# A change to a kernel

A Trainium2 kernel in raw Bass. Each change is traced through the code before it is run; then its result is given, and at the end why.

## The inputs

From the reference program:

~~~python
D_MODEL = 1024
BATCH = 1
SEQ = 256
DEPTH = 2
CHUNK = 64
N_MEM = 256
ROPE_THETA = 10000.0
LN_EPS = 1e-5
POOL_GROUPS = 4
POOL_GROUP_DIM = 128
POOL_WINDOWS = (2, 4, 8, 16)
POOL_WIDTH = POOL_GROUPS * POOL_GROUP_DIM
ATT_HEADS = 8
ATT_HEAD_DIM = 64
ATT_WIDTH = ATT_HEADS * ATT_HEAD_DIM
IDX_HEADS = 8
IDX_HEAD_DIM = 64
TOPK_MAX = 256
Q_BLOCK = 128
MEM_HEADS = 4
MEM_HEAD_DIM = 128
MEM_WIDTH = MEM_HEADS * MEM_HEAD_DIM
N_BRANCH = 3
BRANCH_WIDTH = 512
IN_WIDTHS = (POOL_WIDTH, ATT_WIDTH, ATT_WIDTH, ATT_WIDTH, IDX_HEADS * IDX_HEAD_DIM,
             IDX_HEAD_DIM, IDX_HEADS, MEM_WIDTH, N_BRANCH * D_MODEL)
D_IN = sum(IN_WIDTHS)
N_EXPERTS = 16
N_GROUPS = 4
EXPERTS_PER_GROUP = N_EXPERTS // N_GROUPS
TOP_K_EXPERTS = 2
GROUP_SCORE_TOPK = 2
D_EXPERT = 512
MOE_BLOCK = 128
DN_ALPHA = (2 * DEPTH) ** 0.25
DN_BETA = (8 * DEPTH) ** -0.25
HEAD_DIM = 64
MIX_WIDTH = D_MODEL
N_HEADS_TOTAL = MIX_WIDTH // HEAD_DIM
SWA_HEADS = N_HEADS_TOTAL // 2
WINDOW = 128
def setup_inputs(seed=0):
    out = dict(first_inputs(seed))
    for name, value in second_inputs(seed + 1).items():
        if name != "x":
            out[name + "_2"] = value
    return out
def setup_inputs(seed=0):
    import zlib
    import numpy as np
    out = dict(_drawn_inputs(seed))
    spreads = {}
    factors = {'b_in': 2.811,
     'pool_scale': 5.107,
     'norm1_2': 3.345,
     'swa_q_norm_2': 8.0,
     'swa_k_norm_2': 8.0,
     'swa_sinks_2': 8.0,
     'fox_q_norm_2': 8.0,
     'fox_k_norm_2': 8.0,
     'mlstm_i_bias_2': 64.0,
     'mlstm_out_norm_2': 7.484}
    for name, (base, spread) in spreads.items():
        noise = np.random.default_rng([zlib.crc32(name.encode()), seed]).standard_normal(out[name].shape)
        drawn = base * np.exp(spread * noise) if base else spread * noise
        out[name] = __import__('jax').numpy.asarray(drawn.astype(out[name].dtype))
    for name, factor in factors.items():
        out[name] = (out[name] * factor).astype(out[name].dtype)
    return out
~~~

## The kernel

This version passes the check below. Parts that the changes do not touch are left out, as marked.

~~~python
import numpy as np
from contextlib import ExitStack
import concourse.bass as bass
from concourse import mybir
F32 = mybir.dt.float32
F32R = mybir.dt.float32r
I32 = mybir.dt.int32
ALU = mybir.AluOpType
ACT = mybir.ActivationFunctionType
AX = mybir.AxisListType
P = 128
S = 256
TB = S // P
D = 1024
# ... lines 15 to 17 left out
N_MEM = 256
BANK = 512
POOL_GROUPS = 4
POOL_WINDOWS = (2, 4, 8, 16)
HD = 64
# ... lines 23 to 25 left out
MEM_HEADS = 4
# ... lines 27 to 30 left out
N_EXPERTS, N_GROUPS, PER_GROUP, D_EXPERT = 16, 4, 4, 512
SLOTS = 64
PAIRS = N_EXPERTS // 2
DN_ALPHA = (2 * DEPTH) ** 0.25
LN_EPS = 1e-5
SWA_HEADS, SWA_KV, FOX_HEADS, MLSTM_HEADS = 8, 2, 4, 4
# ... lines 37 to 90 left out
    def wait_ge(self, sem, value):
        if self.passed.get(sem.name, 0) < value:
            self.engine.wait_ge(sem, value)
            self.passed[sem.name] = value
class Signal:
    def __init__(self, sem, per_layer, before=0):
        self.sem, self.per_layer, self.before = sem, per_layer, before
    def at(self, l, i=0):
        return self.sem, self.before + l * self.per_layer + i + 1
    def last(self, l):
        return self.sem, self.before + (l + 1) * self.per_layer
class Steps:
    def __init__(self, lane, sem):
        self.lane, self.sem, self.count = lane, sem, 0
# ... lines 105 to 111 left out
        self.first, self.count, self.full = first, count, full
        self.freed, self.fills, self.turn, self.place = {}, [0] * count, -1, {}
    def take(self, key, freed_by, at=None):
# ... lines 115 to 121 left out
    def of(self, key):
        return self.place[key]
# ... lines 124 to 156 left out
        at = self.pieces[self.started].position
# ... lines 158 to 173 left out
    _, _, (r0, r1), (c0, c1) = piece
    return P, (r1 - r0) // P, c1 - c0
def weight_plan(first_layers, second_layers):
    plan = []
    for l in range(first_layers):
        for cut in Z_CUTS:
# ... lines 180 to 188 left out
        for a in (0, BANK):
            plan += [(w, True) for w in halves("w_out", (l,), (0, D), (a, a + BANK), "rows")]
        for pair in range(PAIRS + 1):
            if pair < PAIRS:
                for w in ("w1", "w3"):
                    both = [halves(w, (l, 2 * pair + j), (0, D), (0, D_EXPERT), "rows") for j in range(2)]
                    plan += [(both[j][half], False) for half in range(2) for j in range(2)]
            if pair:
                both = [halves("w2", (l, 2 * pair - 2 + j), (0, D_EXPERT), (0, D), "cols") for j in range(2)]
                plan += [(both[j][half], False) for half in range(2) for j in range(2)]
    for l in range(second_layers):
        for cut in Z2_CUTS:
            plan += [(w, True) for w in halves("w_in_2", (l,), (0, D), cut, "rows")]
        for a in (0, BANK):
            plan += [(w, False) for w in halves("w_out_2", (l,), (0, D), (a, a + BANK), "rows")]
        for j in range(0, D_FF + BANK, BANK):
            if j < D_FF:
                plan += [(w, True) for w in halves("w_ff1_2", (l,), (0, D), (j, j + BANK), "cols")]
            if j:
                plan += [(w, True) for w in halves("w_ff2_2", (l,), (j - BANK, j), (0, D), "cols")]
    return plan
def packed_places(plan):
    places, at = {}, 0
# ... lines 212 to 220 left out
def build_program(nc, t, out, first_layers=DEPTH, second_layers=DEPTH):
    with ExitStack() as ctx:
        def sb(name, *shape, dt=F32):
            return ctx.enter_context(nc.sbuf_tensor(name + "_sb", [P, *shape], dt))
# ... lines 225 to 227 left out
        def two_faced(name, *shape):
            width = int(np.prod(shape))
            tile = sb(name, *shape)
            rounded_face[tile.name] = nc.alloc_sbuf_tensor_at(name + "_rounded", [P, *shape], F32R,
                                                              offset=nc.sbuf_base - 4 * width)
            return tile
        def rounded(ap):
            return bass.AP(tensor=rounded_face[ap.tensor.name], offset=ap.offset, ap=ap.ap)
        def reread(ap):
            return rounded(ap).bitcast(F32)
        consts = sb("consts", CONST_WIDTH)
# ... lines 239 to 245 stand in the diff
        cut = [0]
        def part(*shape, rows=P):
            width = int(np.prod(shape))
            cut[0] += width
            assert cut[0] <= REGION
            return shaped(region[0:rows, cut[0] - width:cut[0]], *shape)
        def shaped(flat, *shape):
            return flat if len(shape) == 1 else flat.rearrange(
                "p (a b) -> p a b" if len(shape) == 2 else "p (a b c) -> p a b c", **dict(zip("abc", shape)))
# ... lines 255 to 258 left out
        bias_row = region[0:1, cut[0]:cut[0] + C_MQ]
        probs = part(8, S)
        mem_probs = part(MEM_HEADS, S)
# ... lines 262 to 264 left out
        mqT = part(MEM_HEADS, S)
# ... lines 266 to 268 left out
        mem_rows = shaped(region[:, TB * C_MQ + 4 * TB * 5 * HD:TB * C_MQ + 4 * TB * 5 * HD + TB * D], TB, D)
        memT = mergedT
        band = shaped(region[:, band_at:band_at + POOL_GROUPS * TB * S], POOL_GROUPS, TB, S)
        pool_w = shaped(region[:, band_at + POOL_GROUPS * TB * S:band_at + POOL_GROUPS * TB * S + BANK], POOL_GROUPS, P)
        norm_at = band_at + 8 * S
        norm_rows = shaped(region[:, norm_at:norm_at + 2 * D], 2, D)
        def z_probsT(h, n):
            return shaped(z[:, h // 4, C_Q + h % 4 * S:C_Q + (h % 4 + n) * S], n, S)
        cut[0] = 0
        sel = part(TB, N_EXPERTS, SLOTS)
        selT = [part(TB, P) for _ in range(2)]
        tokensT = [part(KC, 4 * SLOTS) for _ in range(2)]
        opened = [part(D_EXPERT) for _ in range(2)]
# ... lines 282 to 293 stand in the diff
        swa = dict(turned=part(TB, 10 * HD), probs=part(8, S), probsT=part(8, S), qT=part(4, S), kT=part(2, S))
        swa["scratch"] = shaped(swa["probsT"].rearrange("p h k -> p (h k)")[:, 0:TB * 10 * HD], TB, 10 * HD)
        fox = dict(turned=part(TB, 8 * HD), scratch=part(TB, 4 * HD), qT=part(2, S), kT=part(2, S),
                   probs=xT[0][:, 0:4, :], probsT=xT[0][:, 4:8, :])
        mls = dict(turned=part(TB, 4 * HD), scratch=part(TB, 8 * HD), qT=part(2, S), kT=part(2, S),
                   probs=xT[1][:, 0:4, :], probsT=xT[1][:, 4:8, :])
        squares = shaped(region[:, 0:TB * D], TB, D)
        hiddenT = [[shaped(region[:, (2 * i + k) * 4 * S + TB * D:(2 * i + k + 1) * 4 * S + TB * D], 4, S) for k in range(2)]
                   for i in range(2)]
        small = sb("small", SMALL)
        penalty = sb("penalty", TB, S)
        over = sb("over", 1, dt=I32)[0:1, :]
        bias_cols = sb("bias_cols", DEPTH, (D_IN - C_MQ) // P)
        pool_scale = sb("pool_scale", DEPTH, POOL_GROUPS)
        router_w = two_faced("router_w", KC, N_EXPERTS)
        router_parts = [two_faced("router_hi", KC, N_EXPERTS), router_w]
        router_b = sb("router_b", N_EXPERTS)
        rms_cols = sb("rms_cols", DEPTH, 2, KC)
        head_gain = sb("head_gain", DEPTH, 4, HD)
        mlstm_gain = sb("mlstm_gain", DEPTH, MLSTM_HEADS * HD)
        sinks = sb("sinks", DEPTH, SWA_HEADS)
        gate_bias = sb("gate_bias", DEPTH, 12)
        positions = sb("positions", TB, dt=I32)
        pos_cos = sb("pos_cos", TB, HALF)
        pos_sin = sb("pos_sin", TB, HALF)
        psum = ctx.enter_context(nc.psum_tensor("psum", [P, 8, BANK], F32))
        def const(name):
            at, width = CONST_AT[name]
            return consts[:, at:at + width]
        ident = const("ident")
        upto = const("upto").rearrange("p (b t) -> p b t", b=TB)
        reach_of = {n: const(n).rearrange("p (b t) -> p b t", b=TB) for n in ("dsa_reach", "swa_reach", "causal")}
        small_at, stats = [0], {}
        def row_of(r, rows):
            return ident[0:rows, r:r + 1].to_broadcast([rows, P])
        def stat(key, *shape):
            if key not in stats:
# ... lines 331 to 333 left out
                stats[key] = shaped(small[:, small_at[0] - width:small_at[0]], *shape)
# ... lines 335 to 338 left out
        dense, loose = Banks(0, 4, bank_full[0:4]), Banks(4, 4, bank_full[4:8])
        held = psum[:, 0:4, :].rearrange("p (b h) n -> p b (h n)", b=TB)
        weights_used, used_count = sem("weights_used"), [0]
        plan = weight_plan(first_layers, second_layers)
        places = packed_places([piece for piece, _ in plan])
# ... lines 344 to 348 left out
        def signal(name, per_layer):
            return Signal(sem(name), per_layer)
# ... lines 351 to 354 left out
        bias_in, mem_in, band_in, norm_in = (signal(n, 1) for n in ("bias_in", "mem_in", "band_in", "norm_in"))
        def landed(s, l, loads):
            return s.sem, 16 * loads * (l + 1)
        xT_hi, xT_lo, x_normed, x_added = (signal(n, c) for n, c in (("xT_hi", 8), ("xT_lo", 8), ("x_normed", 4), ("x_added", 8)))
        ln_aggregated, ln_rooted, ln_shifted, ln_centred = (
            signal(n, c) for n, c in (("ln_aggregated", 2), ("ln_rooted", 2), ("ln_shifted", 2), ("ln_centred", 4)))
        z_made = signal("z_made", 2 * len(Z_CUTS))
        angle_ranged, angle_made, router_hi_made, router_lo_made = (
            signal(n, c) for n, c in (("angle_ranged", 4), ("angle_made", 4), ("router_hi", 1), ("router_lo", 1)))
        iq_roped, iqT_made, ik_roped, ikT_made = (
            signal(n, c) for n, c in (("iq_roped", 2), ("iqT_made", 2), ("ik_roped", 2), ("ikT_made", 1)))
        memT_made, mk_made, mv_made, mq_made = (
            signal(n, c) for n, c in (("memT_made", 4), ("mk_made", 4), ("mv_made_sinks_exped", 2), ("mq_made", 4)))
        related, scored = signal("related", 16), signal("scored", 16)
        differ_made, pooled = signal("differ_made", 4), signal("pooled", 4)
        q_roped, qT_made = signal("q_roped", 4), signal("qT_made", 4)
        dsa_scored, dsa_lowered, dsa_exped, dsa_shared, dsa_turned, dsa_out = (
            signal(n, c) for n, c in (("scores_masked", 16), ("tops_lowered", 2), ("rows_exped", 16), ("rows_shared", 2),
                                      ("probs_turned", 6), ("values_out", 8)))
        mem_scored, mem_lowered, mem_exped, mem_shared, mem_turned, mem_out = (
            signal(n, c) for n, c in (("scores_copied", 8), ("side_tops_lowered", 2), ("side_rows_exped", 8), ("side_rows_shared", 2),
                                      ("side_probs_turned", 4), ("side_values_out", 8)))
        gate_opened, weighed, merged = signal("gate_opened", 24), signal("weighed", 24), signal("merged", 16)
# ... lines 378 to 383 stand in the diff
            signal(n, c) for n, c in (("spread", 8), ("rowsT_made", 8), ("gated", 16), ("slot_gated", 2), ("most_made", 1),
                                      ("top_made", 1), ("over_known", 1)))
        r_hi, r_lo, squared, rms_rooted, rms_shared = (
            signal(n, c) for n, c in (("r_hi", 16), ("r_lo", 16), ("squared", 4), ("rms_rooted", 2), ("rms_shared", 2)))
        z2_made = signal("z2_made", 2 * len(Z2_CUTS))
        swa_summed, swa_rooted, swa_roped, swa_qk_made = (
            signal(n, c) for n, c in (("swa_summed", 4), ("swa_rooted", 4), ("swa_roped", 2), ("swa_qk_made", 3)))
# ... lines 391 to 393 left out
        sink_lowered = signal("sink_lowered", 2)
        decay_low, decay_logged, logs_made, sums_made, keys_added, key_rows_made = (
            signal(n, 1) for n in ("decay_low", "decay_logged", "logs_made", "sums_made", "keys_added", "key_rows_made"))
        fox_summed, fox_rooted, fox_normed, fox_qk_made = (
            signal(n, c) for n, c in (("fox_summed", 4), ("fox_rooted", 4), ("fox_normed", 4), ("fox_qk_made", 2)))
# ... lines 399 to 401 left out
        mls_qk_made, mls_open, mls_gated, mls_lowered, mls_weighed, mls_floored, mls_scored, mls_turned = (
            signal(n, c) for n, c in (("mls_qk_made", 2), ("mls_open", 2), ("mls_gated", 8), ("mls_lowered", 2),
                                      ("mls_weighed", 8), ("mls_floored", 2), ("mls_scored", 8), ("mls_turned", 3)))
        mls_valued, mls_summed, mls_rooted, mls_opened, mls_y = (
            signal(n, c) for n, c in (("mls_valued", 2), ("mls_summed", 2), ("mls_rooted", 2), ("mls_opened", 2), ("mls_y", 1)))
        relued, relu_squared, hidden_hi, hidden_lo = (
            signal(n, 32) for n in ("relued", "relu_squared", "hidden_hi", "hidden_lo"))
        res_added, ff_added = signal("res_added", 4), signal("ff_added", 4)
        cos2 = const("rope_cos").rearrange("p (b d) -> p b d", b=TB)
        sin2 = const("rope_sin").rearrange("p (b d) -> p b d", b=TB)
        routed = sb("routed", 2, TB, N_EXPERTS)
        gates_w, slots = routed[:, 0, :, :], routed[:, 1, :, :]
        slot_gate = sb("slot_gate", PAIRS)
        decay_sums = sb("decay_sums", TB, 8)
        key_rows = upT[0][0:8, :]
        flat_sel = sel.rearrange("p b e s -> p b (e s)")
        def matmul(dst, lhsT, rhs, first, last):
            return nc.tensor.matmul(dst, lhsT, rhs, start=first, stop=last, skip_group_check=True)
        def product(dst, lhsT, rhs, first, last):
            if len(lhsT) == 2 and len(rhs) == 2:
                (p, dp), (q, dq) = ([rounded(o) for o in both] for both in (lhsT, rhs))
# ... lines 423 to 425 left out
            lhsT, rhs = ([reread(o) for o in both] if len(both) == 2 else both for both in (lhsT, rhs))
# ... lines 427 to 498 left out
        def pe_held(l, name, lhs, ready):
            for half in range(2):
                pieces = [ring.next() for _ in range(2)]
                for part_, piece in enumerate(pieces):
                    for b in range(TB):
                        key = (name, l, half, b)
                        if part_ == 0:
                            _, free, full = dense.take(key, x_added.at(l, half * 2 + b) if name == "mixed" else res_added.at(l, half * 2 + b),
# ... lines 507 to 572 left out
        def pe_mem_scores(l, b):
            for h in range(MEM_HEADS):
# ... lines 575 to 578 left out
                matmul(psum[:, i, 0:N_MEM], mqT[:, h, b * P:(b + 1) * P], mkT[:, h, :], True, True).then_inc(full, 1)
# ... lines 580 to 606 left out
        def tensor_mix(l):
# ... lines 608 to 663 left out
            pe_turn_probs(("mem_probs", l, 1), mem_probs, MEM_HEADS, TB, [mem_turned.at(l, 2 + n) for n in range(2)], mem_shared.at(l, 1))
# ... lines 665 to 679 left out
        def tensor_route(l):
            E = N_EXPERTS
            pe_turn_x(l, 1, [x_normed.at(l, b) for b in range(TB)])
# ... lines 683 to 686 left out
            for c in range(KC):
                last = product(psum[0:E, i, 0:S], [w[:, c, :] for w in router_parts], [o[:, c, :] for o in xT], c == 0, c == KC - 1)
# ... lines 689 to 692 left out
            for b in range(TB):
                last = nc.tensor.transpose(psum[:, i, b * E:(b + 1) * E], late_gatesT[:, b * P:(b + 1) * P], ident[0:E, 0:E])
# ... lines 695 to 698 left out
            mask = stat("mask", TB, E)
            for b in range(TB):
                for sb_ in range(b + 1):
                    last = matmul(psum[:, i, b * E:(b + 1) * E], upto[:, sb_, b * P:(b + 1) * P], mask[:, sb_, :], sb_ == 0, sb_ == b)
            last.then_inc(full, 1)
        def pe_dispatch(l, quarter):
            for c in range(0, KC, 2):
# ... lines 706 to 716 stand in the diff
            for name, freed_by in (("w1", sig_read.at(l, pair)), ("w3", rows_made.at(l, pair))):
                i, free, full = loose.take((name, l, pair), freed_by)
                for half in range(2):
                    pieces = [ring.next() for _ in range(2)]
                    pe.wait_ge(*free)
# ... lines 722 to 724 left out
                    for c in range(KC // 2):
                        for j in range(2):
                            at, k = (2 * (pair % 2) + j) * SLOTS, half * KC // 2 + c
                            last = matmul(psum[j * SLOTS:(j + 1) * SLOTS, i, :], src[:, k, at:at + SLOTS],
# ... lines 729 to 732 left out
                            ring.release(piece, loose.of((name, l, pair))[1])
                    else:
                        used(last, *pieces)
        def pe_experts_down(l, pair):
            rows, rowsT = hidden_rows[pair % 2], expertT[pair % 2]
# ... lines 738 to 744 stand in the diff
            pe.wait_ge(*free)
            for f in range(4):
                last = nc.tensor.transpose(psum[:, i, f * P:(f + 1) * P], rows[:, f * P:(f + 1) * P], ident)
            last.then_inc(full, 1)
            for half in range(2):
                pieces = [ring.next() for _ in range(2)]
                i, free, full = loose.take(("y", l, pair, half), gated.at(l, pair * 2 + half))
# ... lines 752 to 755 left out
                for f in range(4):
                    for j in range(2):
                        last = matmul(psum[j * SLOTS:(j + 1) * SLOTS, i, :], rowsT[:, f, j * SLOTS:(j + 1) * SLOTS],
                                      pieces[j].raw[:, f, :], f == 0, f == 3)
                last.then_inc(full, 1)
# ... lines 761 to 767 stand in the diff
                        _, free, full = dense.take(("experts", l, half, b), x_added.at(l, 4 + half * 2 + b), at=b * 2 + half)
# ... lines 769 to 776 stand in the diff
            E = N_EXPERTS
            pe_dispatch(l, 0)
            for pair in range(PAIRS + 1):
                if pair < PAIRS:
                    pe_experts_up(l, pair)
                if pair == 0:
                    i, free, full = loose.take(("slot_gate", l), slot_gated.last(l))
# ... lines 784 to 790 stand in the diff
                    pe.wait_ge(*most_made.at(l))
                    pe.wait_ge(*free)
                    nc.tensor.transpose(psum[0:1, i, 0:P], stat("most", 1), ident).then_inc(full, 1)
                if pair:
                    pe_experts_down(l, pair - 1)
                    if pair % 2 == 1 and pair < PAIRS - 1:
                        pe_dispatch(l, (pair + 1) // 2)
                    pe_gather(l, pair - 1)
        def pe_turn_rms(l, k, ready):
            for n, c in enumerate(range(0, KC, 2)):
# ... lines 801 to 804 left out
                for j in range(2):
                    for b in range(TB):
                        last = nc.tensor.transpose(psum[:, i, j * S + b * P:j * S + (b + 1) * P], x[:, b, (c + j) * P:(c + j + 1) * P], ident)
# ... lines 808 to 857 left out
        def tensor_second(l):
# ... lines 859 to 916 left out
            for j in range(steps + 1):
# ... lines 918 to 930 left out
                if j:
                    hidden = hiddenT[(j - 1) % 2]
                    for half in range(2):
# ... lines 934 to 936 left out
                        for b in range(TB):
                            if j == 1:
                                _, free, full = dense.take(("ff", l, half, b), ff_added.at(l, half * 2 + b), at=b * 2 + half)
# ... lines 940 to 949 left out
        def round_hi(upto_piece):
            while ring.rounded_hi < min(upto_piece, len(ring.pieces)):
                piece = ring.pieces[ring.rounded_hi]
                ring.rounded_hi += 1
                if piece.split:
                    a.wait_ge(*piece.landed)
                    a.wait_ge(*ring.free_at(piece.position + 1))
                    nc.scalar.activation(rounded(piece.hi), piece.raw, ACT.Copy).then_inc(hi_made, 1)
        def act_turned(key, n, width, dst, done):
            i, full = loose.of((*key, n))
            a.wait_ge(*full)
            nc.scalar.activation(dst, psum[:, i, 0:width * S].rearrange("p (c t) -> p c t", c=width), ACT.Copy).then_inc(done.sem, 1)
        def act_probs(key, heads, key_blocks, room, done):
            count = 4 // key_blocks
            for n in range(heads * key_blocks // 4):
                i, full = loose.of((*key, n))
                a.wait_ge(*full)
                nc.scalar.activation(room(n * count, count)[:, :, 0:key_blocks * P],
                                     psum[:, i, :].rearrange("p (h k) -> p h k", h=count), ACT.Copy).then_inc(done.sem, 1)
        def act_values(key, pairs, dst, done):
            for pair in range(pairs):
                i, full = loose.of((*key, pair))
                a.wait_ge(*full)
                nc.scalar.activation(dst(pair), psum[:, i, 0:P], ACT.Copy).then_inc(done.sem, 1)
# ... lines 974 to 981 left out
        def act_xT(l, phase):
            for b in range(TB):
                for c in range(0, KC, 4):
                    i, full = loose.of(("xT", l, phase * 4 + b * 2 + c // 4))
                    a.wait_ge(*full)
                    nc.scalar.activation(rounded(xT[0][:, c:c + 4, b * P:(b + 1) * P]),
                                         psum[:, i, :].rearrange("p (c t) -> p c t", c=4), ACT.Copy).then_inc(xT_hi.sem, 1)
# ... lines 989 to 997 left out
        def act_norm(l, phase):
            moments, root, minus = stat("ln_moments", TB, 2), stat("ln_root", TB), stat("ln_minus", TB)
            a.wait_ge(*ln_aggregated.at(l, phase))
            nc.scalar.activation(root, moments[:, :, 1], ACT.Sqrt, bias=const("ln_eps")).then_inc(ln_rooted.sem, 1)
            a.wait_ge(*ln_shifted.at(l, phase))
            for b in range(TB):
                nc.scalar.activation(x[:, b, :], x[:, b, :], ACT.Identity, bias=minus[:, b:b + 1],
                                     scale=root[:, b:b + 1]).then_inc(ln_centred.sem, 1)
        def scalar_mix(l):
            first = ring_first[l]
            def cut(n):
                round_hi(first + 2 * n + 5)
                c0, c1 = Z_CUTS[n]
                for b in range(TB):
                    i, full = dense.of(("z", l, n, b))
                    a.wait_ge(*full)
                    nc.scalar.activation(z[:, b, c0:c1], psum[:, i, 0:c1 - c0], ACT.Copy).then_inc(z_made.sem, 1)
            def index(b, heads):
                keys = (b + 1) * P
                for h in heads:
# ... lines 1018 to 1022 left out
                    nc.scalar.activation(turned[:, h % 4 // 2, h % 2 * keys:(h % 2 + 1) * keys], psum[:, i, 0:keys], ACT.Relu,
                                         scale=HD ** -0.5).then_inc(related.sem, 1)
            def pool_out(groups):
                for n in groups:
# ... lines 1027 to 1029 left out
                    nc.scalar.activation(branchT[:, n, :], psum[:, i, 0:S], ACT.Copy,
                                         scale=pool_scale[:, l, n:n + 1]).then_inc(pooled.sem, 1)
            def key_piece(n):
                for h in (2 * n, 2 * n + 1):
                    i, full = dense.of(("mk", l, h))
                    a.wait_ge(*full)
                    nc.scalar.activation(mkT[:, h, :], psum[:, i, 0:S], ACT.Copy).then_inc(mk_made.sem, 1)
# ... lines 1037 to 1047 left out
            def mem_out_rows(b):
                for h in range(MEM_HEADS):
                    i, full = loose.of(("mem_out", l, b, h))
                    a.wait_ge(*full)
                    nc.scalar.activation(branchT[:, 8 + h, b * P:(b + 1) * P], psum[:, i, 0:P], ACT.Copy).then_inc(mem_out.sem, 1)
# ... lines 1053 to 1055 left out
            if l == 0:
# ... lines 1057 to 1060 left out
                nc.scalar.activation(rounded(router_parts[0][:, :, :]), router_w[:, :, :], ACT.Copy).then_inc(router_hi_made.sem, 1)
# ... lines 1062 to 1081 left out
            for b in range(TB):
                i, full = dense.of(("mv", l, b))
                a.wait_ge(*full)
                nc.scalar.activation(mv[:, b, :], psum[:, i, :], ACT.Copy).then_inc(mv_made.sem, 1)
# ... lines 1086 to 1092 left out
            act_exps(mem_probs, MEM_HEADS, N_MEM, softmax_stats("mem", 0, MEM_HEADS), mem_lowered.at(l, 0), P ** -0.5, mem_exped)
            merge(0, 1)
            act_exps(probs, DSA_HEADS, P, softmax_stats("dsa", 0, DSA_HEADS), dsa_lowered.at(l, 0), HD ** -0.5, dsa_exped)
            act_probs(("mem_probs", l, 0), MEM_HEADS, TB, mem_room, mem_turned)
# ... lines 1097 to 1099 left out
            act_exps(mem_probs, MEM_HEADS, N_MEM, softmax_stats("mem", 1, MEM_HEADS), mem_lowered.at(l, 1), P ** -0.5, mem_exped)
# ... lines 1101 to 1103 left out
            act_probs(("mem_probs", l, 1), MEM_HEADS, TB, mem_room, mem_turned)
# ... lines 1105 to 1118 left out
            for c in range(4):
                a.wait_ge(*merged.at(l, 8 + 2 * c + 1))
                a.wait_ge(*dense.of(("branch", l, 2, 7))[1])
                nc.scalar.activation(rounded(xT[0][:, 2 * c:2 * c + 2, :]), mergedT[:, 2 * c:2 * c + 2, :], ACT.Copy).then_inc(merged_hi.sem, 1)
            act_norm(l, 0)
# ... lines 1124 to 1129 stand in the diff
            def dispatch_out(quarter):
                for c in range(0, KC, 2):
                    i, full = loose.of(("dispatch", l, quarter * 4 + c // 2))
                    a.wait_ge(*full)
                    nc.scalar.activation(tokensT[quarter % 2][:, c:c + 2, :], psum[:, i, :].rearrange("p (c t) -> p c t", c=2),
                                         ACT.Copy).then_inc(dispatched.sem, 1)
            dispatch_out(0)
            for pair in range(PAIRS + 1):
                if pair < PAIRS:
                    i, full = loose.of(("w1", l, pair))
                    a.wait_ge(*full)
                    if pair > 1:
                        a.wait_ge(*sig_read.at(l, pair - 2))
                    nc.scalar.activation(opened[pair % 2], psum[:, i, :], ACT.Sigmoid).then_inc(sig_made.sem, 1)
# ... lines 1144 to 1153 stand in the diff
            gain = rms_cols[:, l, k, :]
            a.wait_ge(params_in, 16 * PARAM_LOADS)
            for n, c in enumerate(range(0, KC, 2)):
                i, full = loose.of(("rT", l, k, n))
                a.wait_ge(*full)
                for j in range(2):
                    nc.scalar.activation(rounded(xT[0][:, c + j, :]), psum[:, i, j * S:(j + 1) * S], ACT.Copy,
                                         scale=gain[:, c + j:c + j + 1]).then_inc(r_hi.sem, 1)
# ... lines 1162 to 1167 left out
            nc.scalar.activation(share, sums, ACT.Sqrt, bias=const("rms_eps"), scale=1.0 / D).then_inc(rms_rooted.sem, 1)
        def act_root(name, n, heads, summed, rooted, l):
            a.wait_ge(*summed.at(l, n))
            nc.scalar.activation(stat(f"{name}_root{n}", heads), stat(f"{name}_squares{n}", heads), ACT.Sqrt, bias=const("rms_eps"),
                                 scale=1.0 / HD).then_inc(rooted.sem, 1)
# ... lines 1173 to 1184 left out
        def scalar_second(l):
            first = ring_first[2 + l]
            share = stat("rms_share", TB)
            def cut(n):
                round_hi(first + 2 * n + 5)
                c0, c1 = Z2_CUTS[n]
                for b in range(TB):
# ... lines 1192 to 1194 left out
                    nc.scalar.activation(z2[:, b, c0:c1], psum[:, i, 0:c1 - c0], ACT.Copy, scale=share[:, b:b + 1]).then_inc(z2_made.sem, 1)
            def room(which):
                return lambda h, n: which["probsT"][:, h:h + n, :]
            act_rms(l, 0, [ff_added.last(l - 1)] if l else [x_normed.at(first_layers - 1, 2), x_normed.at(first_layers - 1, 3)])
# ... lines 1199 to 1214 left out
            nc.scalar.activation(low, low, ACT.Exp, scale=-1.0).then_inc(*acs.next())
            acs.settle()
            nc.scalar.activation(low, low, ACT.Ln, bias=const("one")).then_inc(decay_logged.sem, 1)
# ... lines 1218 to 1246 left out
            for j in range(D_FF // BANK):
                round_hi(up_first + 4 * j + 5)
                for f in range(4):
# ... lines 1250 to 1256 left out
                    nc.scalar.activation(rounded(hiddenT[j % 2][0][:, f, :]), upT[f % 2][:, :], ACT.Copy).then_inc(hidden_hi.sem, 1)
            round_hi(up_first + 4 * D_FF // BANK)
        def round_lo(upto_piece):
            while ring.rounded_lo < min(upto_piece, len(ring.pieces)):
                piece = ring.pieces[ring.rounded_lo]
                ring.rounded_lo += 1
                if piece.split:
                    v.wait_ge(hi_made, piece.split_count)
                    nc.vector.tensor_tensor(rounded(piece.raw), piece.raw, reread(piece.hi), ALU.subtract).then_inc(lo_made, 1)
        def vec_xT(l, phase):
            for b in range(TB):
                for c in range(0, KC, 4):
# ... lines 1269 to 1272 left out
                    nc.vector.tensor_tensor(rounded(lo), psum[:, i, :].rearrange("p (c t) -> p c t", c=4), reread(hi),
                                            ALU.subtract).then_inc(xT_lo.sem, 1)
        def vec_rope(src, dst, cos, sin, heads, tmp):
# ... lines 1276 to 1286 left out
            nc.vector.tensor_tensor(d[:, :, lo], d[:, :, lo], m[:, :, lo], ALU.subtract).then_inc(*vs.next())
            return nc.vector.tensor_tensor(d[:, :, hi], d[:, :, hi], m[:, :, hi], ALU.add)
        def vec_lowered(name, b, tops, scale, lowered):
            minus, _ = softmax_stats(name, b, tops.shape[1])
            nc.vector.tensor_scalar(minus, tops, -scale, None, ALU.mult).then_inc(lowered.sem, 1)
        def vec_shares(name, b, scores, heads, keys, shared):
            _, sums = softmax_stats(name, b, heads)
# ... lines 1294 to 1299 left out
        def vec_angles():
# ... lines 1301 to 1309 left out
            for b in range(TB):
# ... lines 1311 to 1313 left out
                for n, quarter in ((0, 0.0), (1, 0.25)):
                    r = stat(f"angle{2 * b + n}", HALF)
                    vs.settle()
                    nc.vector.tensor_scalar(turns, ang, 1.0 / two_pi, quarter, ALU.mult, ALU.add).then_inc(*vs.next())
# ... lines 1318 to 1320 left out
                    nc.vector.tensor_scalar(k, k, magic, None, ALU.subtract).then_inc(*vs.next())
# ... lines 1322 to 1341 left out
        def vec_norm(l, phase, name):
            stats_, moments, root, minus = stat("ln_stats", TB, 2, 6), stat("ln_moments", TB, 2), stat("ln_root", TB), stat("ln_minus", TB)
            for half in range(2):
                cols = slice(half * BANK, (half + 1) * BANK)
                for b in range(TB):
                    _, full = dense.of((name, l, half, b))
# ... lines 1348 to 1351 left out
                    nc.vector.bn_stats(stats_[:, b, half, :], x[:, b, cols]).then_inc(*vs.next())
# ... lines 1353 to 1360 left out
            for b in range(TB):
# ... lines 1362 to 1365 left out
                nc.vector.tensor_tensor(x[:, b, :], x[:, b, :], norm_rows[:, 1, :], ALU.add).then_inc(x_normed.sem, 1)
        def vector_mix(l):
# ... lines 1368 to 1404 left out
            def mem_scores(b):
                tops = stat(f"mem_tops{b}", MEM_HEADS)
                for h in range(MEM_HEADS):
                    i, full = loose.of(("mem", l, b, h))
                    v.wait_ge(*full)
                    nc.vector.reduce_max(tops[:, h:h + 1], psum[:, i, 0:N_MEM], AX.X).then_inc(*vs.next())
                    nc.vector.tensor_copy(mem_probs[:, h, :], psum[:, i, 0:N_MEM]).then_inc(mem_scored.sem, 1)
# ... lines 1412 to 1439 left out
            if l == 0:
                vec_angles()
                v.wait_ge(*router_hi_made.at(0))
                nc.vector.tensor_tensor(rounded(router_parts[1][:, :, :]), router_w[:, :, :], reread(router_parts[0][:, :, :]),
                                        ALU.subtract).then_inc(router_lo_made.sem, 1)
# ... lines 1445 to 1503 left out
            for c in range(4):
                v.wait_ge(*merged_hi.at(l, c))
                nc.vector.tensor_tensor(rounded(xT[1][:, 2 * c:2 * c + 2, :]), mergedT[:, 2 * c:2 * c + 2, :],
                                        reread(xT[0][:, 2 * c:2 * c + 2, :]), ALU.subtract).then_inc(merged_lo.sem, 1)
            vec_norm(l, 0, "mixed")
        def vector_route(l):
            E = N_EXPERTS
# ... lines 1511 to 1516 stand in the diff
            v.wait_ge(*scores_made.at(l))
            v.wait_ge(params_in, 16 * PARAM_LOADS)
            def step(ins):
                ins.then_inc(*vs.next())
                vs.settle()
            step(nc.vector.tensor_tensor(biased, scores, router_b[:, :].unsqueeze(1).to_broadcast(bc), ALU.add))
# ... lines 1523 to 1527 left out
            best, chosen, top_, top_g = stat("best", TB, N_GROUPS), stat("chosen", TB, N_GROUPS), stat("top", TB), stat("top_g", TB)
            step(nc.vector.reduce_max(best.rearrange("p b g -> p (b g)"), pairs, AX.X))
            def first_of(values, width, dst):
                row = [P, TB, width]
                ranks = const("descend")[:, E - width:E].unsqueeze(1).to_broadcast(row)
                step(nc.vector.reduce_max(top_, values, AX.X))
                step(nc.vector.tensor_tensor(dst, values, top_.unsqueeze(2).to_broadcast(row), ALU.is_equal))
                step(nc.vector.tensor_tensor(dst, dst, ranks, ALU.mult))
                step(nc.vector.reduce_max(top_g, dst, AX.X))
                step(nc.vector.tensor_tensor(dst, ranks, top_g.unsqueeze(2).to_broadcast(row), ALU.is_equal))
            first_of(best, N_GROUPS, chosen)
            step(nc.vector.tensor_scalar(chosen, chosen, 1.0, -OUT_OF_REACH, ALU.subtract, ALU.mult))
            step(nc.vector.tensor_tensor(
                grouped, grouped, chosen.rearrange("p b g -> p (b g)").unsqueeze(2).to_broadcast([P, TB * N_GROUPS, PER_GROUP]),
                ALU.add))
            first_of(biased, E, hot)
            step(nc.vector.scalar_tensor_tensor(biased, hot, TAKEN, biased, ALU.mult, ALU.add))
            first_of(biased, E, mask)
# ... lines 1546 to 1549 left out
            step(nc.vector.reciprocal(top_, top_))
            step(nc.vector.tensor_tensor(gates_w, ordered, top_.unsqueeze(2).to_broadcast(bc), ALU.mult))
            i, full = loose.of(("order", l))
            v.wait_ge(*full)
            nc.vector.tensor_tensor(slots, psum[:, i, 0:TB * E].rearrange("p (b e) -> p b e", b=TB), mask, ALU.mult).then_inc(slots_made.sem, 1)
            v.wait_ge(*slots_made.at(l, 0))
# ... lines 1556 to 1562 stand in the diff
            for pair in range(PAIRS + 1):
                if pair < PAIRS:
                    sig, rows = opened[pair % 2], hidden_rows[pair % 2]
                    i, _ = loose.of(("w1", l, pair))
                    v.wait_ge(*sig_made.at(l, pair))
# ... lines 1568 to 1574 left out
                if pair == 0:
                    nc.vector.reduce_max(stat("most", 1), slots.rearrange("p b e -> p (b e)"), AX.X).then_inc(most_made.sem, 1)
                    i, full = loose.of(("slot_gate", l))
                    v.wait_ge(*full)
                    for j in range(2):
                        nc.vector.tensor_copy(slot_gate[j * SLOTS:(j + 1) * SLOTS, :],
                                              psum[j * SLOTS:(j + 1) * SLOTS, i, j:PAIRS * E:E + 2]).then_inc(slot_gated.sem, 1)
                    i, full = loose.of(("most", l))
                    top1 = stat("most_of_all", 1)[0:1, :]
                    v.wait_ge(*full)
                    nc.vector.reduce_max(top1, psum[0:1, i, 0:P], AX.X).then_inc(top_made.sem, 1)
                    v.wait_ge(*top_made.at(l))
# ... lines 1587 to 1598 stand in the diff
                i, full = loose.of(("rT", l, k, n))
                for j in range(2):
                    v.wait_ge(*r_hi.at(l, k * 8 + c + 1))
                    nc.vector.scalar_tensor_tensor(rounded(xT[1][:, c + j, :]), psum[:, i, j * S:(j + 1) * S], gain[:, c + j:c + j + 1],
                                                   reread(xT[0][:, c + j, :]), ALU.mult, ALU.subtract).then_inc(r_lo.sem, 1)
# ... lines 1604 to 1606 left out
        def vec_head_norm(name, n, l, src, dst, heads, gain, scale, sq, summed, rooted):
# ... lines 1608 to 1616 left out
            nc.vector.tensor_tensor(d, s, root.unsqueeze(2).to_broadcast([P, heads, HD]), ALU.mult).then_inc(*vs.next())
            vs.settle()
            by = gain if len(gain.shape) == 3 else gain.unsqueeze(1).to_broadcast([P, heads, HD])
            return nc.vector.scalar_tensor_tensor(d, d, scale, by, ALU.mult, ALU.mult)
        def vector_second(l):
# ... lines 1622 to 1639 left out
            def swa_scores(b):
                keys = (b + 1) * P
                tops, sink = stat(f"swa_tops{b}", SWA_HEADS), sinks[:, l, :]
                for h in range(SWA_HEADS):
                    i, full = loose.of(("swa", l, b, h))
                    v.wait_ge(*full)
                    nc.vector.tensor_tensor_reduce(
                        out=swa["probs"][:, h, 0:keys], in0=psum[:, i, 0:keys], in1=reach_of["swa_reach"][:, b, 0:keys], scale=1.0,
# ... lines 1648 to 1655 left out
            def swa_shares(b):
                _, sums = softmax_stats("swa", b, SWA_HEADS)
# ... lines 1658 to 1662 left out
            def decays():
# ... lines 1664 to 1674 left out
                nc.vector.scalar_tensor_tensor(logs, pre, 0.0, low, ALU.min, ALU.subtract).then_inc(logs_made.sem, 1)
            def decay_keys():
# ... lines 1677 to 1683 left out
                nc.vector.tensor_tensor(keys_add[:, :, 4:8], inp, decay_sums[:, :, 4:8], ALU.subtract).then_inc(keys_added.sem, 1)
# ... lines 1685 to 1783 left out
            for half in range(2):
                cols = slice(half * BANK, (half + 1) * BANK)
                for b in range(TB):
                    v.wait_ge(*dense.of(("attended", l, half, b))[1])
                    nc.vector.tensor_tensor(x[:, b, cols], x[:, b, cols], held[:, b, cols], ALU.add).then_inc(res_added.sem, 1)
# ... lines 1789 to 1793 left out
            for j in range(D_FF // BANK):
                round_lo(up_first + 4 * j + 5)
                for f in range(4):
# ... lines 1797 to 1801 left out
                    nc.vector.tensor_tensor(rounded(hiddenT[j % 2][1][:, f, :]), kept, reread(hiddenT[j % 2][0][:, f, :]),
                                            ALU.subtract).then_inc(hidden_lo.sem, 1)
            round_lo(up_first + 4 * D_FF // BANK)
            vs.settle()
            for half in range(2):
                cols = slice(half * BANK, (half + 1) * BANK)
# ... lines 1808 to 1813 left out
        def pool_layer_inputs(l):
# ... lines 1815 to 1820 left out
            if l:
                g.wait_ge(*x_normed.at(l - 1, 3))
# ... lines 1823 to 1847 left out
        def gpsimd_first(l):
# ... lines 1849 to 1851 left out
            g.wait_ge(*x_normed.at(l, 1))
# ... lines 1853 to 1859 left out
        def late_tokens(l):
# ... lines 1861 to 1877 left out
            with nc.If(more > 0):
                bank = [psum[:, 4 + i, :] for i in range(4)]
                rounds = [(e, f) for e in range(N_EXPERTS) for f in range(4)]
                def late_vector():
# ... lines 1882 to 1884 left out
                    nc.vector.tensor_scalar(late_rest, slots, SLOTS - 0.5, None, ALU.is_gt).then_inc(vec_done, 1)
                    w.wait_ge(vec_done, 1)
                    nc.vector.tensor_tensor(late_rest, late_rest, gates_w, ALU.mult).then_inc(vec_done, 1)
# ... lines 1888 to 1937 left out
                def late_sync():
# ... lines 1939 to 1941 left out
                    for n, (e, f) in enumerate(rounds):
                        cols = slice(f * P, (f + 1) * P)
# ... lines 1944 to 1957 left out
        ring_first, at = [], 0
# ... lines 1959 to 2012 left out
~~~

## The check

Each version is built for the chip and then run in the instruction-level simulator with its race detector on. The run must end, and the outputs must be finite and agree with the reference within bounds. A version can fail by a data race, a semaphore race, a deadlock, NaN or inf, wrong values, a read of memory that it has not written, or a refusal by the build. The simulator fills memory that was never written with NaN and refuses most reads of bytes that still belong to an earlier tile.

## Change 1, to the kernel above

~~~diff
--- before.py
+++ after.py
@@ -239,7 +239,7 @@
         slots_of_ring = [two_faced(f"ring{i}", KC * BANK // 2) for i in range(RING)]
         x = sb("x", TB, D)
         xT = [two_faced("xT_hi", KC, S), two_faced("xT_lo", KC, S)]
-        mkT = sb("mkT", MEM_HEADS, N_MEM)
+        mkT = two_faced("mkT", MEM_HEADS, N_MEM)
         mv = sb("mv", TB, BRANCH)
         upT = [sb(f"upT{i}", S) for i in range(2)]
         region = two_faced("region", REGION)
@@ -282,12 +282,16 @@
         hidden_rows = [part(D_EXPERT) for _ in range(2)]
         expertT = [part(4, P) for _ in range(2)]
         expert_out = [part(D) for _ in range(2)]
+        late_w_at = cut[0]
         late_w = [part(KC, P), part(KC, P), part(D)]
         late_gate = part(S)
         late_up = [part(S), part(S)]
         late_gatesT = part(S, rows=N_EXPERTS)
         late_rest = part(TB, N_EXPERTS)
         assert cut[0] <= norm_at
+        x_upper = shaped(region[:, norm_at + 2 * D:norm_at + 2 * D + TB * D], TB, D)
+        x_lower = shaped(region[:, late_w_at:late_w_at + TB * D], TB, D)
+        y_lower_rows = [late_w[2], mkT.rearrange("p h n -> p (h n)")]
         cut[0] = 0
         z2 = part(TB, IN2)
         yT = part(KC, S)
@@ -378,6 +382,7 @@
         merged_hi, merged_lo = signal("merged_hi", 4), signal("merged_lo", 4)
         router_opened, scores_made, mask_made, slots_made, sel_made = (
             signal(n, c) for n, c in (("router_opened", 1), ("scores_made", 1), ("mask_made", 1), ("slots_made", 2), ("sel_made", 2)))
+        x_upper_made, x_lower_made, y_upper_made = (signal(n, c) for n, c in (("x_upper", 2), ("x_lower", 2), ("y_upper", 16)))
         dispatched, sig_made, sig_read, rows_made = (
             signal(n, c) for n, c in (("dispatched", 16), ("sig_made", 8), ("sig_read", 8), ("rows_made", 8)))
         spread, rowsT_made, gated, slot_gated, most_made, top_made, over_known = (
@@ -706,11 +711,15 @@
                 n = quarter * 4 + c // 2
                 i, free, full = loose.take(("dispatch", l, n), dispatched.at(l, n))
                 pe.wait_ge(*sel_made.last(l))
+                pe.wait_ge(*x_upper_made.last(l))
+                pe.wait_ge(*x_lower_made.last(l))
                 pe.wait_ge(*free)
                 for j in range(2):
                     for b in range(TB):
-                        last = matmul(psum[:, i, j * S:(j + 1) * S], x[:, b, (c + j) * P:(c + j + 1) * P],
-                                      flat_sel[:, b, quarter * S:(quarter + 1) * S], b == 0, b == TB - 1)
+                        chosen = rounded(flat_sel[:, b, quarter * S:(quarter + 1) * S])
+                        matmul(psum[:, i, j * S:(j + 1) * S], rounded(x_lower[:, b, (c + j) * P:(c + j + 1) * P]), chosen, b == 0, False)
+                        last = matmul(psum[:, i, j * S:(j + 1) * S], rounded(x_upper[:, b, (c + j) * P:(c + j + 1) * P]), chosen, False,
+                                      b == TB - 1)
                 last.then_inc(full, 1)
         def pe_experts_up(l, pair):
             src = tokensT[pair // 2 % 2]
@@ -738,7 +747,7 @@
             i, free, full = loose.take(("spread", l, pair), spread.at(l, pair))
             pe.wait_ge(*free)
             for b in range(TB):
-                last = nc.tensor.transpose(psum[:, i, b * P:(b + 1) * P], flat_sel[:, b, pair * P:(pair + 1) * P], ident)
+                last = nc.tensor.transpose(psum[:, i, b * P:(b + 1) * P], reread(flat_sel[:, b, pair * P:(pair + 1) * P]), ident)
             last.then_inc(full, 1)
             i, free, full = loose.take(("rowsT", l, pair), rowsT_made.at(l, pair))
             pe.wait_ge(*rows_made.at(l, pair))
@@ -761,7 +770,7 @@
                 for piece in pieces:
                     ring.release(piece, loose.of(("y", l, pair, half))[1])
         def pe_gather(l, pair):
-            sT, y = selT[pair % 2], expert_out[pair % 2]
+            sT, y, y_rest = selT[pair % 2], expert_out[pair % 2], y_lower_rows[pair % 2]
             for half in range(2):
                 for b in range(TB):
                     if pair == 0:
@@ -769,8 +778,9 @@
                         pe.wait_ge(*free)
                     pe.wait_ge(*spread.at(l, pair))
                     pe.wait_ge(*gated.at(l, pair * 2 + half))
-                    last = matmul(held[:, b, half * BANK:(half + 1) * BANK], sT[:, b, :], y[:, half * BANK:(half + 1) * BANK],
-                                  pair == 0, pair == PAIRS - 1)
+                    cols = slice(half * BANK, (half + 1) * BANK)
+                    matmul(held[:, b, cols], rounded(sT[:, b, :]), rounded(y_rest[:, cols]), pair == 0, False)
+                    last = matmul(held[:, b, cols], rounded(sT[:, b, :]), rounded(y[:, cols]), False, pair == PAIRS - 1)
                     if pair == PAIRS - 1:
                         last.then_inc(bank_full[b * 2 + half], 1)
         def tensor_experts(l):
@@ -784,7 +794,7 @@
                     pe.wait_ge(*free)
                     for n in range(PAIRS):
                         for b in range(TB):
-                            last = matmul(psum[:, i, n * E:(n + 1) * E], flat_sel[:, b, n * P:(n + 1) * P], gates_w[:, b, :],
+                            last = matmul(psum[:, i, n * E:(n + 1) * E], reread(flat_sel[:, b, n * P:(n + 1) * P]), gates_w[:, b, :],
                                           b == 0, b == TB - 1)
                     last.then_inc(full, 1)
                     i, free, full = loose.take(("most", l), top_made.at(l))
@@ -1124,6 +1134,9 @@
         def scalar_experts(l):
             E = N_EXPERTS
             act_xT(l, 1)
+            for b in range(TB):
+                a.wait_ge(*x_normed.at(l, b))
+                nc.scalar.activation(rounded(x_upper[:, b, :]), x[:, b, :], ACT.Copy).then_inc(x_upper_made.sem, 1)
             i, full = loose.of(("router", l))
             a.wait_ge(*full)
             nc.scalar.activation(late_gatesT, psum[0:E, i, 0:S], ACT.Sigmoid).then_inc(router_opened.sem, 1)
@@ -1144,10 +1157,17 @@
                 if pair:
                     i, full = loose.of(("spread", l, pair - 1))
                     a.wait_ge(*full)
-                    nc.scalar.activation(selT[(pair - 1) % 2].rearrange("p b t -> p (b t)"), psum[:, i, 0:S], ACT.Copy).then_inc(spread.sem, 1)
+                    nc.scalar.activation(rounded(selT[(pair - 1) % 2].rearrange("p b t -> p (b t)")), psum[:, i, 0:S], ACT.Copy).then_inc(spread.sem, 1)
                     i, full = loose.of(("rowsT", l, pair - 1))
                     a.wait_ge(*full)
                     nc.scalar.activation(expertT[(pair - 1) % 2].rearrange("p f s -> p (f s)"), psum[:, i, :], ACT.Copy).then_inc(rowsT_made.sem, 1)
+                    y = expert_out[(pair - 1) % 2]
+                    for half in range(2):
+                        i, full = loose.of(("y", l, pair - 1, half))
+                        a.wait_ge(*full)
+                        a.wait_ge(*slot_gated.last(l))
+                        nc.scalar.activation(rounded(y[:, half * BANK:(half + 1) * BANK]), psum[:, i, :], ACT.Copy,
+                                             scale=slot_gate[:, pair - 1:pair]).then_inc(y_upper_made.sem, 1)
                     if pair % 2 == 1 and pair < PAIRS - 1:
                         dispatch_out((pair + 1) // 2)
         def act_rms(l, k, ready):
@@ -1511,6 +1531,9 @@
             scores, biased, mask, ordered, hot = (stat(w, TB, E) for w in ("scores", "biased", "mask", "ordered", "hot"))
             bc = [P, TB, E]
             vec_xT(l, 1)
+            for b in range(TB):
+                v.wait_ge(*x_upper_made.at(l, b))
+                nc.vector.tensor_tensor(rounded(x_lower[:, b, :]), x[:, b, :], reread(x_upper[:, b, :]), ALU.subtract).then_inc(x_lower_made.sem, 1)
             i, full = loose.of(("scores", l))
             v.wait_ge(*full)
             nc.vector.tensor_copy(scores.rearrange("p b e -> p (b e)"), psum[:, i, 0:TB * E]).then_inc(scores_made.sem, 1)
@@ -1556,7 +1579,7 @@
             nc.vector.tensor_scalar(slots, slots, -1.0, None, ALU.add).then_inc(slots_made.sem, 1)
             v.wait_ge(*slots_made.at(l, 1))
             for b in range(TB):
-                nc.vector.tensor_tensor(sel[:, b, :, :], const("slot").unsqueeze(1).to_broadcast([P, E, SLOTS]),
+                nc.vector.tensor_tensor(rounded(sel[:, b, :, :]), const("slot").unsqueeze(1).to_broadcast([P, E, SLOTS]),
                                         slots[:, b, :].unsqueeze(2).to_broadcast([P, E, SLOTS]), ALU.is_equal).then_inc(sel_made.sem, 1)
         def vector_experts(l):
             E = N_EXPERTS
@@ -1587,12 +1610,13 @@
                     nc.vector.tensor_scalar(over, top1, SLOTS - 0.5, None, ALU.is_gt).then_inc(over_known.sem, 1)
                     v.wait_ge(*slot_gated.last(l))
                 if pair:
-                    y = expert_out[(pair - 1) % 2]
+                    y, y_rest = expert_out[(pair - 1) % 2], y_lower_rows[(pair - 1) % 2]
                     for half in range(2):
-                        i, full = loose.of(("y", l, pair - 1, half))
-                        v.wait_ge(*full)
-                        nc.vector.tensor_scalar(y[:, half * BANK:(half + 1) * BANK], psum[:, i, :], slot_gate[:, pair - 1:pair], None,
-                                                ALU.mult).then_inc(gated.sem, 1)
+                        i, _ = loose.of(("y", l, pair - 1, half))
+                        cols = slice(half * BANK, (half + 1) * BANK)
+                        v.wait_ge(*y_upper_made.at(l, (pair - 1) * 2 + half))
+                        nc.vector.scalar_tensor_tensor(rounded(y_rest[:, cols]), psum[:, i, :], slot_gate[:, pair - 1:pair], reread(y[:, cols]),
+                                                       ALU.mult, ALU.subtract).then_inc(gated.sem, 1)
         def vec_rms(l, k):
             gain = rms_cols[:, l, k, :]
             for n, c in enumerate(range(0, KC, 2)):
~~~

### Trace

1. Hunks in order.
 - `mkT` becomes two-faced; its size stays 4*256 = 1024 floats.
 - `x_upper`, `x_lower` and `y_lower_rows` are views into `region` and `mkT`.
 - Three signals are added: `x_upper` 2, `x_lower` 2 and `y_upper` 16 per layer.
 - Dispatch becomes two F32R products per block.
 - The spread transpose and the slot_gate product read `sel` through `reread`.
 - Gather becomes two F32R products.
 - ScalarE writes `x_upper`, a rounded `selT`, and `y` from PSUM.
 - VectorE writes `x_lower`, a rounded `sel`, and `y_rest` in place of the scaled `y`.

2. Do the new views fit and keep clear of live routing tiles? By floats: `sel` 2048, `selT` 512 (2560), `tokensT` 4096 (6656), `opened` 1024 (7680), `hidden_rows` 1024 (8704), `expertT` 1024 (9728), `expert_out` 2048 (11776). So `late_w_at` = 11776. `x_lower` takes 11776 to 13824, which is exactly `late_w[0]` and `late_w[1]`. `late_w[2]` takes 13824 to 14848 and serves as the even `y_rest`. `late_gatesT`, written early by the router sigmoid, starts at 14848 + 256 + 512 = 15616, so it is clear. `assert cut[0] <= norm_at` covers all of these.

3. `x_upper` starts at `norm_at + 2 * D`, just past `norm_rows`, and is 2048 floats long. Its end is at least 15904 + 4096 = 20000. REGION and `band_at` are in left-out lines, so whether the end lies inside cannot be summed. This stays open as an unseen constant.

4. What held those bytes in the mix, and can a mix reader still be running? ScalarE writes `x_upper` after `a.wait_ge(*x_normed.at(l, b))`, indices 0 and 1, the first norm's final adds. Those follow `vec_norm`, which waits on the "mixed" banks. These come from PE after the branch products, which PE completes in issue order. The last printed readers of the merged data are ScalarE's `merged_hi` copies and VectorE's `merged_lo` subtracts, both ahead of the norm. The norm-row load by GpSimd after `x_normed.at(l, 1)` would land below `x_upper`, if that is what its left-out lines do. The next layer's `band` and `pool_w` loads wait on `x_normed.at(l - 1, 3)`, after the experts.

5. `x_lower`: VectorE waits `x_upper_made.at(l, b)`, which also puts it behind ScalarE's earlier work. It reads `x` and `reread(x_upper)`. The producer of `x` is VectorE itself, reached through ScalarE's wait on `x_normed`, so the read-after-write has a semaphore. PE then waits `x_upper_made.last(l)` and `x_lower_made.last(l)`, values 2(l+1) each, and both loops increment twice. The counts agree.

6. Dispatch flags. For j = 0: lower b0 start, upper b0, lower b1, upper b1 stop. For j = 1 the start clears the bank's written bits, but j = 0 has finished and only its data is needed. The sum is lower + upper times a 0/1 `sel`, which recovers nearly full x. Every F32R operand has a rounded writer: `rounded(x_upper)`, `rounded(x_lower)` and `rounded(sel)`.

7. Other readers of `sel`: the spread transpose and the slot_gate product both use `reread`, F32 beside F32 `ident` and `gates_w`. One-hot values survive rounding. `selT` is written rounded and read rounded in gather, its only printed reader.

8. The y path at pair = 1: PE issues y half 0 and half 1; ScalarE waits full and `slot_gated.last(l)`, writes rounded `y[:, 0:512]` with a [P,1] scale, and increments `y_upper_made` index 0. VectorE waits value 16l+1, reads the same bank afterwards, computes psum*gate − reread(y), and increments `gated`. The two engines never read the bank together, and the bank is freed by `gated`. VectorE's removed `full` wait is implied by ScalarE's. The Trainium skill's PSUM page says two engines on one bank at once collide; here the second starts only on the first's completion. At pair = 8 the index is 14 + half, the last being 15 of 16.

9. Operands: VectorE has one PSUM input, one SBUF tensor and one SBUF pointer scalar, all from partition 0. The VectorE limit of a single PSUM tensor holds. ScalarE's Copy with a pointer scale matches its described affine.

10. Buffer reuse. ScalarE overwrites `y[0]` at pair = 3 (expert 2). PE's gather of pair 0 precedes `pe_experts_down(2)` on PE, matmuls complete in order, and ScalarE waits on the bank filled by the latter. VectorE's read of the old `y[0]` ended before gather 0, which waits `gated`. `y_rest` follows the same chain through `y_upper_made`.

11. `mkT` as odd `y_rest`: first written for expert 1, well after PE's memory-score reads of this layer. In layer l+1, ScalarE's `mkT` write waits on "mk" banks that PE fills after gather 7. Ordered. A mixed face is no trouble: mk writes and score reads stay F32.

12. Deadlock? ScalarE at pair p: sigmoid(p), spread(p-1), rowsT(p-1), y(p-1), dispatch_out. PE: up(p), spread, rowsT, y, dispatch, gather. y needs `rowsT_made`, earlier on ScalarE. Dispatch's banks are freed by `gated`, which needs ScalarE's y, also earlier than its `dispatch_out`. `slot_gated` is produced by VectorE at pair 0, after PE's slot_gate product, while ScalarE's first wait on it is at pair 1. PE up(1) does need sig_read(0) and rows_made(0), both from VectorE's pair 0. No cycle.

13. Gather: start only on `y_rest` at pair 0, one bank per (b, half); afterwards both accumulate, and the stop is on the last. `held[:, b, cols]` is a whole bank. The increment on the last matmul covers the earlier one by PE order.

14. The late path reloads `late_w`, which now holds live rows. Its loads are in left-out lines. It is a separate conditional, but its start order is not shown. `mkT.rearrange` is called on the tile itself; the language's `tensor.rearrange` form supports that kind of call.

15. Weighing: no printed line shows a fault. The riskiest new access is the odd `y_rest` in `mkT` together with the shared y bank, closed by `v.wait_ge(*y_upper_made.at(l, (pair - 1) * 2 + half))`. What remains uncertain is the unseen REGION end for `x_upper` and the late loads. The forecast is a pass.

Verdict before the run: it passes the check (chance of passing: 77 in 100).

### Result

The version passed the check. It also gave the right result on a Trainium2 chip.

## Why change 1 passed

A near version read memory that it had not written, or went out of bounds:

~~~text
RuntimeError: Attempt to read data for sbuf tensor region_sb (id: 35) accessed memory that's potentially conflicting with
  - region_rounded_61 (line 231, 
~~~

From that version to this one:

~~~diff
--- before.py
+++ after.py
@@ -748,5 +748,5 @@
             pe.wait_ge(*free)
             for b in range(TB):
-                last = nc.tensor.transpose(psum[:, i, b * P:(b + 1) * P], flat_sel[:, b, pair * P:(pair + 1) * P], ident)
+                last = nc.tensor.transpose(psum[:, i, b * P:(b + 1) * P], reread(flat_sel[:, b, pair * P:(pair + 1) * P]), ident)
             last.then_inc(full, 1)
             i, free, full = loose.take(("rowsT", l, pair), rowsT_made.at(l, pair))
@@ -795,5 +795,5 @@
                     for n in range(PAIRS):
                         for b in range(TB):
-                            last = matmul(psum[:, i, n * E:(n + 1) * E], flat_sel[:, b, n * P:(n + 1) * P], gates_w[:, b, :],
+                            last = matmul(psum[:, i, n * E:(n + 1) * E], reread(flat_sel[:, b, n * P:(n + 1) * P]), gates_w[:, b, :],
                                           b == 0, b == TB - 1)
                     last.then_inc(full, 1)
~~~

The easiest place to break was the plain-name reading of `sel`. VectorE now writes it as `rounded(sel[:, b, :, :])`, so the bytes belong to the F32R face. Dispatch reads that face directly. Two older readers still need F32 operands beside `ident` and `gates_w`, and both go through `reread(...)`, which takes the rounded face and bitcasts it to F32.

The near version differs only there: the spread transpose and the slot_gate product used bare `flat_sel[...]`, a view of `region`. Its message, a read of `region_sb` conflicting with `region_rounded_61`, fits the slot_gate product. The message is cut off, and its printed part names no instruction; likely the slot_gate product met it.

The rule comes from the message and the code's `reread` helper: most reads of bytes last written under one face must go through that face. The 0/1 values would be the same under either name, so the refusal concerns the name.

The new y path holds because ScalarE finishes before VectorE reads the same bank, by `v.wait_ge(*y_upper_made.at(l, (pair - 1) * 2 + half))`.

The trace in hindsight. The forecast was right. Step 7 decided it, but only partly: it saw both `reread` calls and closed on "One-hot values survive rounding". The near run shows that the name the bytes were written under decides, not the values.

Step 10's "(expert 2)" is pair index 2, experts 4 and 5. Step 11's "for expert 1" is pair index 1, experts 2 and 3. Step 12's "Dispatch's banks are freed by `gated`" holds for two of the four: if the loose banks rotate, the four takes before a later dispatch are spread, rowsT and two y, freed by `spread`, `rowsT_made` and `gated` twice. No cycle follows.

Steps 3, 4 and 14 rested partly on left-out lines. The pass settles the REGION fit; whether the late path ran is not shown.

To carry over. When a change makes a buffer's writer use the rounded face, list every other reader of those bytes and check which face each reads through: most reads, the slot_gate product's here among them, need that face, by `rounded` or `reread`, even where the values would be identical.
